# A change to a kernel

A Trainium2 kernel in raw Bass. Each change is traced through the code before it is run; then its result is given, and at the end why.

## The inputs

From the reference program:

~~~python
D_MODEL = 1024
BATCH = 1
SEQ = 2048
DEPTH = 1
DEC_BATCH = 8
DEC_SEQ = 16
PAST_LEN = 128
CHUNK = 64
Q_BLOCK = 128
RMS_EPS = 1e-6
ATTN_WIDTH = D_MODEL // 2
A_HEAD_DIM = 64
A_HEADS = ATTN_WIDTH // (2 * A_HEAD_DIM)
QK_A = A_HEADS * 2 * A_HEAD_DIM
REC_WIDTH = D_MODEL - ATTN_WIDTH
R_HEADS = 4
R_DV = REC_WIDTH // R_HEADS
R_DK = 128
FK_R = R_HEADS * R_DK
SPLITS = list(np.cumsum([QK_A, QK_A, ATTN_WIDTH, FK_R, FK_R, REC_WIDTH])[:].tolist())
IN_COLS = 2 * QK_A + ATTN_WIDTH + 2 * FK_R + 2 * REC_WIDTH
MIX_WIDTH = ATTN_WIDTH + REC_WIDTH
N_GROUPS = 4
EXPERTS_PER_GROUP = 8
N_EXPERTS = N_GROUPS * EXPERTS_PER_GROUP
TOP_K = 2
D_EXPERT = 512
ROW_BLOCK = 128
kernel_name = "hymba_diffattn_hgrn2_hmoe_stream"
F32 = jnp.float32
_drawn_inputs = setup_inputs
def setup_inputs(seed: int = 0) -> dict:
    key = jax.random.key(seed)
    ks = jax.random.split(key, 24)
    nrm = lambda k, s, sc: jax.random.normal(k, s, F32) * sc
    gain = lambda k, s: 1.0 + 0.02 * jax.random.normal(k, s, F32)
    return {
        "x_prompt": nrm(ks[0], (BATCH, SEQ, D_MODEL), 1.0),
        "x_sample": nrm(ks[1], (DEC_BATCH, DEC_SEQ, D_MODEL), 1.0),
        "cache_k": nrm(ks[2], (DEPTH, DEC_BATCH, PAST_LEN, A_HEADS, 2 * A_HEAD_DIM), 1.0),
        "cache_v": nrm(ks[3], (DEPTH, DEC_BATCH, PAST_LEN, A_HEADS, 2 * A_HEAD_DIM), 1.0),
        "state_rec": nrm(ks[4], (DEPTH, DEC_BATCH, R_HEADS, R_DK, R_DV), 0.5),
        "w_in": nrm(ks[5], (DEPTH, D_MODEL, IN_COLS), D_MODEL ** -0.5),
        "lam_q1": nrm(ks[6], (DEPTH, A_HEAD_DIM), 0.1),
        "lam_k1": nrm(ks[7], (DEPTH, A_HEAD_DIM), 0.1),
        "lam_q2": nrm(ks[8], (DEPTH, A_HEAD_DIM), 0.1),
        "lam_k2": nrm(ks[9], (DEPTH, A_HEAD_DIM), 0.1),
        "subln_w": gain(ks[10], (DEPTH, 2 * A_HEAD_DIM)),
        "lb_param": nrm(ks[11], (DEPTH + 1, FK_R), 0.5),
        "gnorm_w": gain(ks[12], (DEPTH, R_DV)),
        "w_out": nrm(ks[13], (DEPTH, MIX_WIDTH, D_MODEL), MIX_WIDTH ** -0.5),
        "norm1_w": gain(ks[14], (DEPTH, D_MODEL)),
        "norm2_w": gain(ks[15], (DEPTH, D_MODEL)),
        "w_group": nrm(ks[16], (DEPTH, D_MODEL, N_GROUPS), D_MODEL ** -0.5),
        "w_router": nrm(ks[17], (DEPTH, D_MODEL, N_EXPERTS), D_MODEL ** -0.5),
        "w_e_gate": nrm(ks[18], (DEPTH, N_EXPERTS, D_MODEL, D_EXPERT), D_MODEL ** -0.5),
        "w_e_up": nrm(ks[19], (DEPTH, N_EXPERTS, D_MODEL, D_EXPERT), D_MODEL ** -0.5),
        "w_e_down": nrm(ks[20], (DEPTH, N_EXPERTS, D_EXPERT, D_MODEL), D_EXPERT ** -0.5),
        "final_w": gain(ks[21], (D_MODEL,)),
    }
def setup_inputs(seed=0):
    import zlib
    import numpy as np
    out = dict(_drawn_inputs(seed))
    spreads = {}
    factors = {'lam_k2': 6.252,
     'subln_w': 2.707,
     'gnorm_w': 12.038,
     'final_w': 7.493,
     'lam_q1': 3.599,
     'norm2_w': 4.285}
    for name, (base, spread) in spreads.items():
        noise = np.random.default_rng([zlib.crc32(name.encode()), seed]).standard_normal(out[name].shape)
        drawn = base * np.exp(spread * noise) if base else spread * noise
        out[name] = __import__('jax').numpy.asarray(drawn.astype(out[name].dtype))
    for name, factor in factors.items():
        out[name] = (out[name] * factor).astype(out[name].dtype)
    return out
~~~

## The kernel

This version passes the check below. Parts that the changes do not touch are left out, as marked.

~~~python
from contextlib import ExitStack
import concourse.bass as bass
from concourse import mybir
P = 128
D = 1024
DC = D // P
SEQ = 2048
NT = SEQ // P
TILES = NT + 1
HEADS = 4
HW = 512
EPS = 1e-6
N_GRP = 4
N_EXP = 32
# ... lines 15 to 17 left out
PAD_ROWS = P // 2
# ... lines 19 to 22 left out
DEC = 16
F32 = mybir.dt.float32
I32 = mybir.dt.int32
U32 = mybir.dt.uint32
# ... lines 27 to 37 left out
        self.eng, self.sem, self.base, self.n = eng, sem, 0, 0
# ... lines 39 to 45 left out
    def after(self, ins):
        ins.then_inc(self.sem, 1)
        self.n += 1
        self.eng.wait_ge(self.sem, self.base + self.n)
# ... lines 50 to 54 left out
    def sem(name):
        held.append(nc.alloc_semaphore(name))
        return held[-1]
# ... lines 58 to 61 left out
def wait(eng, sem, value):
    if not isinstance(value, int) or value > 0:
        eng.wait_ge(sem, value)
# ... lines 65 to 73 left out
def project(nc, dr, consts):
    ident = consts["ident"]
    with ExitStack() as ctx:
        sb = lambda n, s, d=F32: ctx.enter_context(nc.sbuf_tensor(n, s, d))
        ps = lambda n, s, d=F32: ctx.enter_context(nc.psum_tensor(n, s, d))
        sem = stage_semaphores(nc, ctx)
# ... lines 80 to 103 left out
        A = sb("scores_T", [P, HW])
        S = sb("state", [P, HW])
# ... lines 106 to 120 left out
        lps = [ps(f"level_psum{s}", [P, HW]) for s in range(2)]
# ... lines 122 to 125 left out
        x_in = sem("x_loaded")
# ... lines 127 to 142 left out
        block = ctx.enter_context(nc.Block())
# ... lines 144 to 255 left out
            act.wait_ge(consts["sem"], consts["n"])
# ... lines 257 to 356 left out
            dve.wait_ge(consts["sem"], consts["n"])
# ... lines 358 to 525 left out
            def turn(t):
                pe.wait_ge(h_ok, t + 1)
                wait(pe, hT_act, t)
                wait(pe, hT_dve, t)
                for c in range(DC):
                    mm = pe.transpose(hps[:, c // 4, (c % 4) * P:(c % 4 + 1) * P], h[:, c * P:(c + 1) * P], ident[:, :])
                mm.then_inc(hT_ps, 1)
# ... lines 533 to 611 left out
            pe.wait_ge(consts["sem"], consts["n"])
# ... lines 613 to 633 left out
def seg_of(i):
    return [(4 * s, min(4, i + 1 - 4 * s)) for s in range(i // 4 + 1)]
def attend(nc, dr, consts):
    ident = consts["ident"]
    scale = 64 ** -0.5
    NSEG = [len(seg_of(i)) for i in range(NT)]
    BASE = [sum(NSEG[:i]) for i in range(NT)]
    PER_HEAD = sum(NSEG)
    with ExitStack() as ctx:
        sb = lambda n, s, d=F32: ctx.enter_context(nc.sbuf_tensor(n, s, d))
        ps = lambda n, s, d=F32: ctx.enter_context(nc.psum_tensor(n, s, d))
        sem = stage_semaphores(nc, ctx)
        q = sb("att_q", [P, NT, HW])
# ... lines 647 to 653 stand in the diff
        zsum = sb("seg_sum", [P, 2, 2, 4])
        fac = sb("seg_factor", [P, 2, 2, 4])
# ... lines 656 to 659 left out
        sps = [ps(f"score_psum{s}", [P, 2, HW]) for s in range(2)]
# ... lines 661 to 666 left out
        nM_ok, ef_ok, w_ok = sem("row_max_ready"), sem("seg_factor_exp"), sem("weights_ready")
# ... lines 668 to 673 stand in the diff
        def _(sp):
            for n, name in enumerate(("lam_q1", "lam_k1", "lam_q2", "lam_k2")):
                sp.dma_start(lamv[:, n, :], dr[name].to_broadcast([P, 64])).then_inc(lam_in, 16)
            for g in range(4):
                c = slice(4 * g, 4 * g + 4)
                sp.dma_start(q[:, c, :], dr["z"][QA][c].rearrange("t p d -> p t d")).then_inc(q_in[g], 16)
                sp.dma_start(k[:, c, :], dr["z"][KT][c].rearrange("t p d -> p t d")).then_inc(k_in[g], 16)
                sp.dma_start(v[:, c, :], vp[c].rearrange("t p d -> p t d")).then_inc(v_in[g], 16)
            att = dr["att"]
            with sp.Fori(0, HEADS) as h:
                for i in range(NT):
                    sp.wait_ge(o_ok, h * NT + i + 1)
# ... lines 686 to 691 stand in the diff
            act.sem_inc(wt_sb, 2)
            act.wait_ge(lam_e, 1)
            nc.scalar.activation(lamd[:, 0:2], lamd[:, 2:4], ACT.Exp).then_inc(lam_e, 1)
            def expo(h, i, s):
# ... lines 696 to 705 stand in the diff
                act.wait_ge(nM_ok, h * NT + i + 1)
                for c in range(2):
                    ins = nc.scalar.activation(fac[:, i % 2, c, 0:NSEG[i]], nmax[:, i % 2, c, 0:NSEG[i]], ACT.Exp,
                                               scale=-1.0, bias=tot[:, i % 2, c:c + 1])
                ins.then_inc(ef_ok, 1)
            def copy_T(h, i, s):
                n = h * PER_HEAD + BASE[i] + s
                kw = seg_of(i)[s][1]
                act.wait_ge(tg_ps, n + 1)
                act.wait_ge(pv, n + 1)
# ... lines 716 to 735 stand in the diff
            tt, ts, stt = nc.vector.tensor_tensor, nc.vector.tensor_scalar, nc.vector.scalar_tensor_tensor
            red = nc.vector.tensor_reduce
            dve.sem_inc(o_free, 2)
            dve.wait_ge(lam_in, 64)
            chain.after(tt(lamv[:, 0:4:2, :], lamv[:, 0:4:2, :], lamv[:, 1:4:2, :], ALU.mult))
            red(lamd[:, 2:4], lamv[:, 0:4:2, :], AX.X, ALU.add).then_inc(lam_e, 1)
# ... lines 742 to 747 left out
            def maps(h, i):
                if i % 4 == 0:
                    dve.wait_ge(q_in[i // 4], 16)
                if i >= 2:
                    dve.wait_ge(s_ps, h * PER_HEAD + BASE[i - 1])
                for c in range(2):
                    r = slice(64 * c, 64 * c + 64)
                    ins = ts(qz[r, i % 2, c, :], q[r, i, bass.ds(h * P, P)], scale, None, ALU.mult)
                ins.then_inc(qz_ok, 1)
            def seg_max(h, i, s):
                n = h * PER_HEAD + BASE[i] + s
                kw = seg_of(i)[s][1]
# ... lines 760 to 763 left out
                red(nmax[:, i % 2, :, s:s + 1], sp_[:, :, 0:kw * P], AX.X, ALU.max, negate=True).then_inc(m_ok, 1)
            def row_max(h, i):
                dve.wait_ge(m_ok, h * PER_HEAD + BASE[i] + NSEG[i])
                red(tot[:, i % 2, 0:2], nmax[:, i % 2, :, 0:NSEG[i]], AX.X, ALU.min).then_inc(nM_ok, 1)
            def factors(h, i):
                n, b = NSEG[i], i % 2
                dve.wait_ge(ef_ok, h * NT + i + 1)
                dve.wait_ge(e_ok, h * PER_HEAD + BASE[i] + n + 2)
                chain.after(tt(zsum[:, b, :, 0:n], zsum[:, b, :, 0:n], fac[:, b, :, 0:n], ALU.mult))
                chain.after(red(tot[:, b, 2:4], zsum[:, b, :, 0:n], AX.X, ALU.add))
                chain.after(nc.vector.reciprocal(tot[:, b, 4:6], tot[:, b, 2:4]))
# ... lines 775 to 819 stand in the diff
                if s == 0:
# ... lines 821 to 824 left out
                for c in range(2):
                    mm = pe.matmul(sps[(BASE[i] + s) % 2][:, c, 0:kw * P], qz[:, i % 2, c, :],
                                   k[:, k0:k0 + kw, bass.ds(h * P, P)], start=True, stop=True)
                mm.then_inc(s_ps, 1)
            def turn(h, i, s):
                n = h * PER_HEAD + BASE[i] + s
                k0, kw = seg_of(i)[s]
                pe.wait_ge(w_ok, n + 1)
# ... lines 833 to 839 stand in the diff
                    pe.sem_inc(wt_tile, 1)
            def weighted(h, i, s):
                n = h * PER_HEAD + BASE[i] + s
                k0, kw = seg_of(i)[s]
                if s == 0:
                    if i % 4 == 0:
                        pe.wait_ge(v_in[i // 4], 16)
                    if i >= 2:
                        pe.wait_ge(o_ok, h * NT + i - 1)
                pe.wait_ge(wt_sb, n + 3)
                for b in range(kw):
                    mm = pe.matmul(ops[i % 2][:, 0:P], wT[:, (BASE[i] + s) % 2, b * P:(b + 1) * P],
                                   v[:, k0 + b, bass.ds(h * P, P)], start=(s == 0 and b == 0),
# ... lines 853 to 872 stand in the diff
    WIN = P + DEC
    with ExitStack() as ctx:
        sb = lambda n, s, d=F32: ctx.enter_context(nc.sbuf_tensor(n, s, d))
        ps = lambda n, s, d=F32: ctx.enter_context(nc.psum_tensor(n, s, d))
        sem = stage_semaphores(nc, ctx)
# ... lines 878 to 892 left out
        sps = ps("smp_score_psum", [P, 2, HW])
# ... lines 894 to 900 left out
        o_ps, o_ok, o_out = sem("smp_o_in_psum"), sem("smp_o_ready"), sem("smp_o_stored")
        block = ctx.enter_context(nc.Block())
        @block.sync
        def _(sp):
            for n, name in enumerate(("lam_q1", "lam_k1", "lam_q2", "lam_k2")):
                sp.dma_start(lamv[:, n, :], dr[name].to_broadcast([P, 64])).then_inc(lam_in, 16)
            sp.dma_start(q[:, :], dr["z"][QA][NT]).then_inc(new_in, 16)
            sp.dma_start(kn[:, :], dr["z"][KT][NT]).then_inc(new_in, 16)
            sp.dma_start(vn[:, :], dr["v_sample"].rearrange("l b t h d -> (l b t) (h d)")).then_inc(new_in, 16)
            sp.dma_start(kc[:, :, :], dr["cache_k"].rearrange("l b t h d -> t (l b) (h d)")).then_inc(kc_in, 16)
            sp.dma_start(vc[:, :, :], dr["cache_v"].rearrange("l b t h d -> t (l b) (h d)")).then_inc(vc_in, 16)
            sp.wait_ge(o_ok, HEADS)
            sp.dma_start(dr["att"][NT], orow[:, :]).then_inc(o_out, 16)
            sp.wait_ge(o_out, 16)
        @block.gpsimd
        def _(pool):
            chain = Chain(pool, pool_step)
            chain.after(pool.memset(hide[:, :], 0.0))
            own = hide[:, P:2 * P].rearrange("p (b r) -> p b r", r=DEC)
            chain.after(pool.affine_select(out=own, in_=own, compare_op=ALU.is_ge, fill=HIDDEN, base=0,
                                           pattern=[[-DEC, DEC_B], [0, DEC]], channel_multiplier=1))
            pool.affine_select(out=own, in_=own, compare_op=ALU.is_ge, fill=HIDDEN, base=DEC - 1,
                               pattern=[[DEC, DEC_B], [0, DEC]], channel_multiplier=-1).then_inc(hide_ok, 1)
        @block.scalar
        def _(act):
            act.wait_ge(lam_e, 1)
            nc.scalar.activation(lamd[:, 0:2], lamd[:, 2:4], ACT.Exp).then_inc(lam_e, 1)
            for h in range(HEADS):
                act.wait_ge(kT_ps, h + 1)
                nc.scalar.copy(kcT[:, h % 2, :, :].rearrange("p b t -> p (b t)"),
                               kps[:, :, :].rearrange("p a n -> p (a n)")).then_inc(kT_ok, 1)
                act.wait_ge(m_ok, h + 1)
                for c in range(2):
                    ins = nc.scalar.activation(s_sb[:, c, :], s_sb[:, c, :], ACT.Exp, bias=nM[:, c:c + 1], accum_out=zs[:, c:c + 1])
                ins.then_inc(e_ok, 1)
        @block.vector
        def _(dve):
# ... lines 938 to 953 left out
            for h in range(HEADS):
                hc = slice(h * P, (h + 1) * P)
                wait(dve, s_ps, h)
                for c in range(2):
# ... lines 958 to 960 left out
                    ins = ts(own, q[r, hc].rearrange("p (b r) -> p b r", r=DEC), scale, None, ALU.mult)
                ins.then_inc(qz_ok, 1)
                dve.wait_ge(s_ps, h + 1)
                for c in range(2):
                    ins = tt(s_sb[:, c, :], sps[:, c, 0:2 * P], hide[:, :], ALU.add)
# ... lines 966 to 971 left out
                stt(out=s_sb[:, 0, :], in0=s_sb[:, 0, :], scalar=rz[:, 0:1], in1=s_sb[:, 1, :], op0=ALU.mult,
                    op1=ALU.add).then_inc(w_ok, 1)
# ... lines 974 to 980 left out
        def _(pe):
# ... lines 982 to 1007 left out
                mm.then_inc(o_ps, 1)
# ... lines 1009 to 1014 stand in the diff
        sem = stage_semaphores(nc, ctx)
        wo = sb("w_out_sb", [P, DC, D])
        wr = sb("w_router_sb", [P, DC, LOGITS])
        n2 = sb("norm2_row", [P, D])
# ... lines 1019 to 1049 left out
        full = sb("entry_there", [P, N_EXP, TILES])
        rank = sb("entry_rank", [P, N_EXP * TILES])
        en_of = sb("entry_number", [P, N_EXP * TILES])
        ee_of = sb("entry_expert", [P, N_EXP, TILES])
        th_of = sb("entry_start", [P, TILES])
# ... lines 1055 to 1060 stand in the diff
        lps = ps("logit_psum", [P, HW])
        rps = ps("rank_psum", [P, 2, N_EXP])
# ... lines 1063 to 1069 left out
        gm_ok, ge_ok, ev_ok, ee_ok = sem("group_max"), sem("group_exp"), sem("expert_top2"), sem("gate_exp")
# ... lines 1071 to 1076 stand in the diff
        h2 = dr["h2"][0:TILES * P].rearrange("(t p) d -> t p d", p=P)
        STEPS = TILES + 2
        def steps(eng, step, chain=None, per_step=0):
# ... lines 1080 to 1093 left out
        def _(sp):
            sp.sem_inc(h_free, 2)
            def load(t, u):
                wait(sp, y_ok, t - 1)
                sp.dma_start(m[:, u, 0:HW], row(dr["att"], t)).then_inc(m_in[u], 16)
                sp.dma_start(m[:, u, HW:D], row(dr["rec"], t)).then_inc(m_in[u], 16)
                src = dr["x_sample"].rearrange("b t d -> (b t) d") if isinstance(t, int) and t == NT else row(xp, t)
                sp.dma_start(x[:, u, :], src).then_inc(m_in[u], 16)
            def step(t, u):
                if there(t):
                    load(t, u)
                if isinstance(t, int) and t == 0:
                    sp.dma_start(sub[:, :], dr["subln_w"].to_broadcast([P, P])).then_inc(rows_in, 16)
                    sp.dma_start(wo[:, :, :], dr["w_out"].rearrange("l (c p) n -> p (l c) n", p=P)).then_inc(wo_in, 16)
                    sp.dma_start(n2[:, :], dr["norm2_w"].to_broadcast([P, D])).then_inc(rows_in, 16)
# ... lines 1109 to 1121 left out
        def _(pool):
            chain = Chain(pool, pool_step)
            kw = dict(allow_small_or_imprecise_dtypes=True)
            chain.after(pool.iota(init[:, :, :], [[0, 5], [1, P]], base=2 * TILES * P, channel_multiplier=0))
            pool.dma_start(dr["table"].rearrange("(a b) r o -> a (b r o)", b=5), init[:, :, :].rearrange("a b r -> a (b r)")).then_inc(tab_out, 16)
# ... lines 1127 to 1142 left out
            pool.sem_inc(sc_free, 2)
            pool.wait_ge(tab_out, 16)
            def step(t, u):
                if there(t - 2):
                    pool.wait_ge(pos_ok, t)
                    pool.sem_inc(pool_stand, 1)
                    for c in range(2):
                        pool.indirect_dma_start(
                            out=dr["table"].rearrange("a r o -> (a r) o"),
                            out_offset=bass.IndirectOffsetOnAxis(ap=posi[:, u, c:c + 1], axis=0),
                            in_=slot_now[:, u, c:c + 1], in_offset=None).then_inc(sc_out, 16)
                    pool.wait_ge(sc_out, 32 * (t - 1))
                    pool.sem_inc(sc_free, 1)
# ... lines 1156 to 1161 stand in the diff
            eps = consts["eps"][:, 0:1]
            def att_stats(t, u):
                act.wait_ge(m_in[u], 48 * ((t - u) // 2) + 48 if isinstance(t, int) else (t - u) * 24 + 48)
                for hd in range(HEADS):
# ... lines 1166 to 1189 left out
            act.wait_ge(consts["sem"], consts["n"])
# ... lines 1191 to 1193 left out
        def _(dve):
            chain = Chain(dve, dve_step)
            tt, ts, stt = nc.vector.tensor_tensor, nc.vector.tensor_scalar, nc.vector.scalar_tensor_tensor
            red, cp = nc.vector.tensor_reduce, nc.vector.tensor_copy
            def mix(t, u):
                dve.wait_ge(ar_ok, t + 1)
                for hd in range(HEADS):
                    c = slice(hd * P, (hd + 1) * P)
                    ins = stt(out=m[:, u, c], in0=m[:, u, c], scalar=ast[:, u, 8 + hd:9 + hd], in1=sub[:, :], op0=ALU.mult, op1=ALU.mult)
# ... lines 1203 to 1240 left out
            def positions(t, u):
# ... lines 1242 to 1246 left out
                for c in range(2):
                    ins = tt(hit[:, c, :], oh[:, u, c, :], place[:, :], ALU.mult)
# ... lines 1249 to 1251 left out
                cp(slot_now[:, u, :], slot[:, bass.ds(t, 1), :].rearrange("p o c -> p (o c)")).then_inc(pos_ok, 1)
            slot_now = keep["slot_now"]
            def step(t, u):
                if there(t):
                    dve.wait_ge(mT_ps, t + 1)
                    cp(mT[:, u, 4:8, :].rearrange("p c t -> p (c t)"), mps[:, 1, :]).then_inc(mT_dve, 1)
# ... lines 1258 to 1263 left out
                if there(t - 1):
                    dve.wait_ge(hT_ps, t)
                    cp(hT[:, 4:8, :].rearrange("p c t -> p (c t)"), hps[:, 1, :]).then_inc(hT_dve, 1)
# ... lines 1267 to 1269 left out
            dve.sem_inc(pos_ok, 1)
# ... lines 1271 to 1279 left out
            chain.after(ts(rank[:, :], rank[:, :], me[:, 0:1], None, ALU.is_equal))
            chain.after(tt(one_row[:, :], rank[:, :], en_of[:, :], ALU.mult))
            chain.after(red(lst[:, 0:1], one_row[:, :], AX.X, ALU.add))
            chain.after(tt(one_row[:, :], rank[:, :], ee_of[:, :, :].rearrange("p e j -> p (e j)"), ALU.mult))
# ... lines 1284 to 1293 stand in the diff
                pe.wait_ge(mix_ok, t + 1)
                wait(pe, mT_act, t)
                wait(pe, mT_dve, t)
                for c in range(DC):
                    mm = pe.transpose(mps[:, c // 4, (c % 4) * P:(c % 4 + 1) * P], m[:, u, c * P:(c + 1) * P], ident[:, :])
# ... lines 1299 to 1336 left out
            pe.wait_ge(rows_in, 64)
# ... lines 1338 to 1349 stand in the diff
        ps = lambda n, s, d=F32: ctx.enter_context(nc.psum_tensor(n, s, d))
# ... lines 1351 to 1357 stand in the diff
        sg = sb("silu_gate", [P, D_EXP])
        a = sb("hidden", [P, D_EXP])
        aT = sb("hidden_T", [P, 2, FC, P])
        out = sb("block_out", [P, 2, D])
        xps = ps("block_rows_T_psum", [P, 2, HW])
        gps, ups = ps("gate_psum", [P, D_EXP]), ps("up_psum", [P, D_EXP])
# ... lines 1364 to 1378 stand in the diff
        def _(sp):
            n = load(sp, trips[0:1, 0:1], 1, MAXT)
# ... lines 1381 to 1439 stand in the diff
            def copy_x(b, u):
                act.wait_ge(x_ps, b + 1)
# ... lines 1442 to 1446 left out
            def copy_a(b, u):
# ... lines 1448 to 1455 stand in the diff
                copy_out(b - 1, 1 - u)
# ... lines 1457 to 1469 left out
        def _(dve):
            chain = Chain(dve, step_)
            tt, ts, cp = nc.vector.tensor_tensor, nc.vector.tensor_scalar, nc.vector.tensor_copy
            n = load(dve, trips[0:1, 0:1], 1, MAXT)
            def copy_x(b, u):
                dve.wait_ge(x_ps, b + 1)
                cp(xT[:, u, 4:8, :].rearrange("p c t -> p (c t)"), xps[:, 1, :]).then_inc(x_dve, 1)
            def hidden(b):
                dve.wait_ge(eg_ok, b + 1)
                chain.after(ts(sg[:, :], sg[:, :], 1.0, None, ALU.add))
                chain.after(nc.vector.reciprocal(sg[:, :], sg[:, :]))
                chain.after(tt(sg[:, :], gps[:, :], sg[:, :], ALU.mult))
                dve.wait_ge(u_ps, b + 1)
# ... lines 1483 to 1490 stand in the diff
                copy_out(b - 1, 1 - u)
# ... lines 1492 to 1503 left out
        def _(pe):
            n = load(pe, trips[0:1, 0:1], 1, MAXT)
            def turn_x(b, u):
                half = b // 2 if isinstance(b, int) else None
                pe.wait_ge(x_in[u], 16 * half + 16 if half is not None else (b - u) * 8 + 16)
# ... lines 1509 to 1512 left out
                mm.then_inc(x_ps, 1)
            def in_count(b, u):
                return 16 * (b // 2) + 16 if isinstance(b, int) else (b - u) * 8 + 16
            def gate_up(b, u):
                pe.wait_ge(x_act, b + 1)
                pe.wait_ge(x_dve, b + 1)
                wait(pe, a_ok, b)
                pe.wait_ge(g_in[u], in_count(b, u))
                for c in range(DC):
                    mm = pe.matmul(gps[:, :], xT[:, u, c, :], wg[:, u, c, :], start=(c == 0), stop=(c == DC - 1))
                mm.then_inc(g_ps, 1)
                pe.wait_ge(u_in[u], in_count(b, u))
                for c in range(DC):
                    mm = pe.matmul(ups[:, :], xT[:, u, c, :], wu[:, u, c, :], start=(c == 0), stop=(c == DC - 1))
                mm.then_inc(u_ps, 1)
            def turn_a(b, u):
                pe.wait_ge(a_ok, b + 1)
                wait(pe, aT_ok, b)
                for c in range(FC):
                    mm = pe.transpose(aps[:, c * P:(c + 1) * P], a[:, c * P:(c + 1) * P], ident[:, :])
                mm.then_inc(a_ps, 1)
            def down(b, u):
                pe.wait_ge(aT_ok, b + 1)
                pe.wait_ge(d_in[u], in_count(b, u))
                wait(pe, d_act, b)
                wait(pe, d_dve, b)
                for half in range(2):
                    for c in range(FC):
                        mm = pe.matmul(dps[:, half, :], aT[:, u, c, :], wd[:, u, c, half * HW:(half + 1) * HW],
                                       start=(c == 0), stop=(c == FC - 1))
                mm.then_inc(d_ps, 1)
            def blk(b, u):
                gate_up(b, u)
# ... lines 1546 to 1551 stand in the diff
            turn_a(0, 0)
            blk(1, 1)
            blk(2, 0)
            with pe.Fori(1, n) as i:
                blk(i * 2 + 1, 1)
                blk(i * 2 + 2, 0)
            down(n * 2, 0)
def finish(nc, dr, consts, keep):
    y, gates = keep["y"], keep["gates"]
    with ExitStack() as ctx:
        sb = lambda n, s, d=F32: ctx.enter_context(nc.sbuf_tensor(n, s, d))
        sem = stage_semaphores(nc, ctx)
# ... lines 1564 to 1569 left out
        y_ok, r_ok, o_ok, o_out = sem("moe_added"), sem("final_rstd"), sem("out_ready"), [sem(f"out_stored{u}") for u in range(2)]
        act_step, dve_step = sem("p6_act_step"), sem("p6_dve_step")
        block = ctx.enter_context(nc.Block())
        moe = dr["moe"][0:2 * TILES * P].rearrange("(t p c) d -> t p (c d)", p=P, c=2)
        yp = dr["y_prompt"].rearrange("b (t p) d -> (b t) p d", p=P)
        @block.sync
        def _(sp):
            def load(t):
                wait(sp, y_ok, t - 3)
                sp.dma_start(e[:, t % 4, :, :].rearrange("p c d -> p (c d)"), moe[t]).then_inc(e_in[t % 4], 16)
            sp.dma_start(fw[:, :], dr["final_w"].to_broadcast([P, D])).then_inc(fw_in, 16)
# ... lines 1581 to 1591 left out
        def _(act):
            chain = Chain(act, act_step)
            for t in range(TILES):
                act.wait_ge(y_ok, t + 1)
                chain.after(nc.scalar.activation(junk[:, :], y[:, t, :], ACT.Square, accum_out=st[:, t, 0:1]))
                chain.after(nc.scalar.activation(st[:, t, 1:2], st[:, t, 0:1], ACT.Ln, scale=1.0 / D, bias=consts["eps"][:, 0:1]))
                nc.scalar.activation(st[:, t, 2:3], st[:, t, 1:2], ACT.Exp, scale=-0.5).then_inc(r_ok, 1)
        @block.vector
        def _(dve):
            chain = Chain(dve, dve_step)
            stt = nc.vector.scalar_tensor_tensor
            dve.wait_ge(fw_in, 16)
            def add(t):
                dve.wait_ge(e_in[t % 4], 16 * (t // 4) + 16)
                chain.after(stt(out=y[:, t, :], in0=e[:, t % 4, 0, :], scalar=gates[:, t, 0:1], in1=y[:, t, :], op0=ALU.mult, op1=ALU.add))
                stt(out=y[:, t, :], in0=e[:, t % 4, 1, :], scalar=gates[:, t, 1:2], in1=y[:, t, :], op0=ALU.mult, op1=ALU.add).then_inc(y_ok, 1)
            add(0)
            for t in range(TILES):
# ... lines 1610 to 1612 left out
                wait(dve, o_out[t % 2], 16 * (t // 2))
                stt(out=o[:, t % 2, :], in0=y[:, t, :], scalar=st[:, t, 2:3], in1=fw[:, :], op0=ALU.mult, op1=ALU.mult).then_inc(o_ok, 1)
def make_consts(nc, ctx):
    sb = lambda n, s, d=F32: ctx.enter_context(nc.sbuf_tensor(n, s, d))
    sem = lambda n: ctx.enter_context(nc.semaphore(n))
    c = {"ident": sb("ident", [P, P]), "eps": sb("eps_col", [P, 1])}
    c["sem"] = sem("consts_ready")
    c["zeroed"] = sem("consts_zeroed")
    with nc.Block() as block:
        @block.gpsimd
        def _(g):
            g.memset(c["ident"][:, :], 0.0).then_inc(c["zeroed"], 1)
            g.memset(c["eps"][:, :], EPS).then_inc(c["sem"], 1)
            g.wait_ge(c["zeroed"], 1)
            g.affine_select(out=c["ident"][:, :], in_=c["ident"][:, :], compare_op=ALU.not_equal, fill=1.0,
                            base=0, pattern=[[-1, P]], channel_multiplier=1).then_inc(c["sem"], 1)
    c["n"] = 2
    return c
def build(nc, dr):
# ... lines 1632 to 1634 left out
    dr["table"] = nc.dram_tensor("scratch_table", [N_EXP * TILES + 1, P, 1], U32, kind="Internal").ap()
    dr["h2"] = nc.dram_tensor("scratch_h2", [TILES * P + PAD_ROWS, D], F32, kind="Internal").ap()
    dr["moe"] = nc.dram_tensor("scratch_moe", [2 * (TILES * P + PAD_ROWS), D], F32, kind="Internal").ap()
    with ExitStack() as ctx:
        consts = make_consts(nc, ctx)
        project(nc, dr, consts)
# ... lines 1641 to 1647 stand in the diff
        finish(nc, dr, consts, keep)
# ... lines 1649 to 1660 left out
    arrays, dr = {}, {}
# ... lines 1662 to 1666 left out
        dr[name] = nc.dram_tensor(f"in_{name}", a.shape, _mybir.dt.from_np(a.dtype), kind="ExternalInput").ap()
    for name, shape in _OUTS:
        dr[name] = nc.dram_tensor(f"out_{name}", shape, _mybir.dt.float32, kind="ExternalOutput").ap()
# ... lines 1670 to 1672 left out
~~~

## The check

Each version is built for the chip and then run in the instruction-level simulator with its race detector on. The run must end, and the outputs must be finite and agree with the reference within bounds. A version can fail by a data race, a semaphore race, a deadlock, NaN or inf, wrong values, a read of memory that it has not written, or a refusal by the build. The simulator fills memory that was never written with NaN and refuses most reads of bytes that still belong to an earlier tile.

## Change 1, to the kernel above

~~~diff
--- before.py
+++ after.py
@@ -647,7 +647,7 @@
         k = sb("att_k", [P, NT, HW])
         v = sb("att_v", [P, NT, HW])
         qz = sb("q_by_map", [P, 2, 2, P])
-        pr = sb("probs", [P, 2, 2, SEQ])
+        pr = sb("probs", [P, 3, 2, SEQ])
         wT = sb("weights_T", [P, 2, HW])
         o = sb("att_o", [P, 2, P])
         nmax = sb("neg_max", [P, 2, 2, 4])
@@ -668,6 +668,7 @@
         tg_ps, wt_sb, pv, wt_tile = sem("weights_T_in_psum"), sem("weights_T_copied"), sem("pv_done"), sem("probs_used")
         o_ok, o_free = sem("att_o_ready"), sem("att_o_free")
         att_out = [sem(f"att_stored{s}") for s in range(2)]
+        fac_ok, w1_ok, stand = sem("factors_ready"), sem("second_map_weighed"), sem("p2_pool_stand")
         block = ctx.enter_context(nc.Block())
         vp = dr["v_prompt"].rearrange("l b (t p) h d -> (l b t) p (h d)", p=P)
         @block.sync
@@ -686,6 +687,16 @@
                     sp.dma_start(att[i][:, bass.ds(h * P, P)], o[:, i % 2, :]).then_inc(att_out[i % 2], 16)
                     sp.wait_ge(att_out[i % 2], (h * (NT // 2) + i // 2) * 16 + 16)
                     sp.sem_inc(o_free, 1)
+        @block.gpsimd
+        def _(pool):
+            with pool.Fori(0, HEADS) as h:
+                for i in range(NT):
+                    pool.wait_ge(fac_ok, h * NT + i + 1)
+                    for s in range(NSEG[i]):
+                        k0, kw = seg_of(i)[s]
+                        p1 = pr[:, i % 3, 1, k0 * P:(k0 + kw) * P]
+                        pool.sem_inc(stand, 1)
+                        pool.tensor_scalar(p1, p1, fac[:, i % 2, 1, s:s + 1], 1.0, ALU.mult, ALU.mult).then_inc(w1_ok, 1)
         @block.scalar
         def _(act):
             act.sem_inc(e_ok, 2)
@@ -696,10 +707,11 @@
                 n = h * PER_HEAD + BASE[i] + s
                 k0, kw = seg_of(i)[s]
                 if s == 0:
-                    act.wait_ge(wt_tile, h * NT + i + 1)
+                    if i >= 3:
+                        act.wait_ge(wt_tile, h * NT + i - 2)
                 act.wait_ge(m_ok, n + 1)
                 for c in range(2):
-                    ins = nc.scalar.activation(pr[:, i % 2, c, k0 * P:(k0 + kw) * P], sps[(BASE[i] + s) % 2][:, c, 0:kw * P],
+                    ins = nc.scalar.activation(pr[:, i % 3, c, k0 * P:(k0 + kw) * P], sps[(BASE[i] + s) % 2][:, c, 0:kw * P],
                                                ACT.Exp, bias=nmax[:, i % 2, c, s:s + 1], accum_out=zsum[:, i % 2, c, s:s + 1])
                 ins.then_inc(e_ok, 1)
             def factor(h, i):
@@ -716,20 +728,20 @@
                 r = (BASE[i] + s) % 2
                 nc.scalar.copy(wT[:, r, 0:kw * P], tps[r][:, 0:kw * P]).then_inc(wt_sb, 1)
             with act.Fori(0, HEADS) as h:
-                for i in range(NT + 1):
+                for i in range(NT + 2):
                     cur = NSEG[i] if i < NT else 0
-                    old = NSEG[i - 1] if i else 0
+                    old = NSEG[i - 2] if i >= 2 else 0
                     if cur:
                         expo(h, i, 0)
-                    if old:
-                        factor(h, i - 1)
                     if cur > 1:
                         expo(h, i, 1)
                     for s in range(max(cur - 2, old)):
                         if s < old:
-                            copy_T(h, i - 1, s)
+                            copy_T(h, i - 2, s)
                         if s + 2 < cur:
                             expo(h, i, s + 2)
+                    if cur:
+                        factor(h, i)
         @block.vector
         def _(dve):
             chain = Chain(dve, dve_step)
@@ -775,45 +787,46 @@
                 chain.after(tt(tot[:, b, 2:4], tot[:, b, 4:6], coef[:, :], ALU.mult))
                 for c in range(2):
                     ins = ts(fac[:, b, c, 0:n], fac[:, b, c, 0:n], tot[:, b, 2 + c:3 + c], None, ALU.mult)
-                chain.after(ins)
+                ins.then_inc(fac_ok, 1)
             def weigh(h, i, s):
-                b = i % 2
+                b, r = i % 2, i % 3
                 k0, kw = seg_of(i)[s]
                 c = slice(k0 * P, (k0 + kw) * P)
-                chain.after(ts(pr[:, b, 1, c], pr[:, b, 1, c], fac[:, b, 1, s:s + 1], None, ALU.mult))
-                stt(out=pr[:, b, 0, c], in0=pr[:, b, 0, c], scalar=fac[:, b, 0, s:s + 1], in1=pr[:, b, 1, c],
+                dve.wait_ge(w1_ok, h * PER_HEAD + BASE[i] + s + 1)
+                stt(out=pr[:, r, 0, c], in0=pr[:, r, 0, c], scalar=fac[:, b, 0, s:s + 1], in1=pr[:, r, 1, c],
                     op0=ALU.mult, op1=ALU.add).then_inc(w_ok, 1)
             def out_row(h, i):
                 dve.wait_ge(pv, h * PER_HEAD + BASE[i] + NSEG[i] + 2)
                 dve.wait_ge(o_free, h * NT + i + 1)
                 nc.vector.tensor_copy(o[:, i % 2, :], ops[i % 2][:, 0:P]).then_inc(o_ok, 1)
-            steps = 5 * NT + PER_HEAD + NT
+            steps = 4 * NT + NT
             with dve.Fori(0, HEADS) as h:
                 chain.loop(h, steps)
                 maps(h, 0)
-                for i in range(NT + 1):
+                for i in range(NT + 2):
                     cur = NSEG[i] if i < NT else 0
-                    old = NSEG[i - 1] if i else 0
+                    old = NSEG[i - 2] if i >= 2 else 0
                     if i + 1 < NT:
                         maps(h, i + 1)
                     if cur:
                         seg_max(h, i, 0)
-                    if old:
-                        row_max(h, i - 1)
+                    mid = NSEG[i - 1] if 1 <= i <= NT else 0
+                    if mid:
                         factors(h, i - 1)
-                    for s in range(max(cur - 1, old)):
-                        if s < old:
-                            weigh(h, i - 1, s)
+                    for s in range(max(cur - 1, mid)):
                         if s + 1 < cur:
                             seg_max(h, i, s + 1)
-                    if i >= 2:
-                        out_row(h, i - 2)
+                        if s < mid:
+                            weigh(h, i - 1, s)
+                    if cur:
+                        row_max(h, i)
+                    if i >= 3:
+                        out_row(h, i - 3)
                 out_row(h, NT - 1)
             chain.end_loop(HEADS)
         @block.tensor
         def _(pe):
             pe.sem_inc(pv, 2)
-            pe.sem_inc(wt_tile, 2)
             def scores(h, i, s):
                 n = h * PER_HEAD + BASE[i] + s
                 k0, kw = seg_of(i)[s]
@@ -833,7 +846,7 @@
                 pe.wait_ge(wt_sb, n + 1)
                 for b in range(kw):
                     mm = pe.transpose(tps[(BASE[i] + s) % 2][:, b * P:(b + 1) * P],
-                                      pr[:, i % 2, 0, (k0 + b) * P:(k0 + b + 1) * P], ident[:, :])
+                                      pr[:, i % 3, 0, (k0 + b) * P:(k0 + b + 1) * P], ident[:, :])
                 mm.then_inc(tg_ps, 1)
                 if s == NSEG[i] - 1:
                     pe.wait_ge(tg_ps, n + 1)
@@ -853,20 +866,20 @@
                                    stop=(s == NSEG[i] - 1 and b == kw - 1))
                 mm.then_inc(pv, 1)
             with pe.Fori(0, HEADS) as h:
-                for i in range(NT + 1):
+                for i in range(NT + 2):
                     cur = NSEG[i] if i < NT else 0
-                    old = NSEG[i - 1] if i else 0
+                    old = NSEG[i - 2] if i >= 2 else 0
                     for s in range(min(cur, 2)):
                         scores(h, i, s)
                     for s in range(max(cur - 2, old)):
                         if s < old:
-                            turn(h, i - 1, s)
+                            turn(h, i - 2, s)
                         if s + 2 < cur:
                             scores(h, i, s + 2)
-                        if 0 < s <= old:
-                            weighted(h, i - 1, s - 1)
-                    if old and old >= max(cur - 2, old):
-                        weighted(h, i - 1, old - 1)
+                        if 0 < s < old:
+                            weighted(h, i - 2, s - 1)
+                    if old:
+                        weighted(h, i - 2, old - 1)
 def attend_sample(nc, dr, consts):
     ident = consts["ident"]
     scale = 64 ** -0.5
@@ -1009,6 +1022,7 @@
 def mix_and_route(nc, dr, consts, keep):
     ident = consts["ident"]
     y, gates, work, trips = keep["y"], keep["gates"], keep["work"], keep["trips"]
+    slot_all, tok_all = keep["slot_all"], keep["tok_all"]
     with ExitStack() as ctx:
         sb = lambda n, s, d=F32: ctx.enter_context(nc.sbuf_tensor(n, s, d))
         ps = lambda n, s, d=F32: ctx.enter_context(nc.psum_tensor(n, s, d))
@@ -1055,6 +1069,9 @@
         one_row = sb("one_row", [P, N_EXP * TILES])
         me = sb("list_place", [P, 1])
         lst = sb("block_list", [P, 4])
+        blk_at = sb("block_queue_row", [P, 1], U32)
+        blk_rows = sb("block_queue_rows", [P, P], U32)
+        blk = sb("block_queue_floats", [P, P])
         mps = ps("mix_T_psum", [P, 2, HW])
         yps = ps("y_psum", [P, 2, HW])
         hps = ps("h2_T_psum", [P, 2, HW])
@@ -1071,6 +1088,7 @@
         both_ok, rk_ps, pos_ok, sc_free = sem("one_hots_ready"), sem("ranks_in_psum"), sem("positions_ready"), sem("positions_free")
         sc_out = sem("table_scattered")
         stand, pool_stand = sem("dve_stand"), sem("pool_stand")
+        blk_in, blk_ok, blk_ps = sem("block_rows_loaded"), sem("block_rows_as_floats"), sem("block_rows_in_psum")
         lst_ok, lst_ps, zero_ok = sem("list_ready"), sem("list_in_psum"), sem("zero_rows_ready")
         block = ctx.enter_context(nc.Block())
         xp = dr["x_prompt"].rearrange("b (t p) d -> (b t) p d", p=P)
@@ -1156,6 +1174,9 @@
             slot_now = posi[:, :, :]
             slot_now = keep["slot_now"]
             steps(pool, step)
+            pool.wait_ge(lst_ok, 1)
+            pool.indirect_dma_start(out=blk_rows[:, :], out_offset=None, in_=dr["table"].rearrange("a r o -> a (r o)"),
+                                    in_offset=bass.IndirectOffsetOnAxis(ap=blk_at[:, :], axis=0)).then_inc(blk_in, 16)
         @block.scalar
         def _(act):
             chain = Chain(act, act_step)
@@ -1284,10 +1305,16 @@
             chain.after(red(lst[:, 1:2], one_row[:, :], AX.X, ALU.add))
             chain.after(ts(lst[:, 3:4], me[:, :], lst[:, 2:3], float(N_EXP * TILES), ALU.is_gt, ALU.mult))
             chain.after(tt(lst[:, 0:1], lst[:, 0:1], lst[:, 3:4], ALU.add))
-            ts(lst[:, 2:3], lst[:, 2:3], 0.5, -0.25, ALU.mult, ALU.add).then_inc(lst_ok, 1)
+            chain.after(ts(lst[:, 2:3], lst[:, 2:3], 0.5, -0.25, ALU.mult, ALU.add))
+            cp(blk_at[:, :], lst[:, 0:1]).then_inc(lst_ok, 1)
             dve.wait_ge(lst_ps, 1)
-            cp(work[:, :, :], lps[0:1, 0:2 * P].rearrange("p (a n) -> p a n", a=2))
-            chain.after(cp(trips[:, :], lps[0:1, 2 * P:2 * P + 1]))
+            cp(work[:, :], lps[0:1, 0:P])
+            chain.after(cp(trips[:, :], lps[0:1, P:P + 1]))
+            dve.wait_ge(blk_in, 16)
+            cp(blk[:, :], blk_rows[:, :]).then_inc(blk_ok, 1)
+            dve.wait_ge(blk_ps, 1)
+            chain.after(cp(slot_all[:, :], lps[:, 2 * P:3 * P]))
+            ts(tok_all[:, :], slot_all[:, :], 0.5, -0.25, ALU.mult, ALU.add)
         @block.tensor
         def _(pe):
             def turn_mix(t, u):
@@ -1338,12 +1365,14 @@
             pe.wait_ge(iota_ok, 1)
             steps(pe, step)
             pe.wait_ge(lst_ok, 1)
-            for c in range(3):
-                mm = pe.matmul(lps[0:1, c * P:(c + 1) * P], lst[:, c:c + 1], ident[:, :], start=True, stop=True)
+            for c in range(2):
+                mm = pe.matmul(lps[0:1, c * P:(c + 1) * P], lst[:, c + 1:c + 2], ident[:, :], start=True, stop=True)
             mm.then_inc(lst_ps, 1)
+            pe.wait_ge(blk_ok, 1)
+            pe.transpose(lps[:, 2 * P:3 * P], blk[:, :], ident[:, :]).then_inc(blk_ps, 1)
 def experts(nc, dr, consts, keep):
     ident = consts["ident"]
-    work, trips = keep["work"], keep["trips"]
+    work, trips, slot_all, tok_all = keep["work"], keep["trips"], keep["slot_all"], keep["tok_all"]
     FC = D_EXP // P
     with ExitStack() as ctx:
         sb = lambda n, s, d=F32: ctx.enter_context(nc.sbuf_tensor(n, s, d))
@@ -1351,7 +1380,7 @@
         sem = stage_semaphores(nc, ctx)
         wg, wu = sb("w_gate_sb", [P, 2, DC, D_EXP]), sb("w_up_sb", [P, 2, DC, D_EXP])
         wd = sb("w_down_sb", [P, 2, FC, D])
-        slots = sb("block_slots", [P, 4], U32)
+        slots = sb("block_slots", [P, 2], U32)
         toks = sb("block_tokens", [P, 2], U32)
         xg = sb("block_rows", [P, 2, D])
         xT = sb("block_rows_T", [P, 2, DC, P])
@@ -1364,15 +1393,17 @@
         aps = ps("hidden_T_psum", [P, HW])
         dps = ps("down_psum", [P, 2, HW])
         g_in, u_in, d_in = ([sem(f"w_{n}_loaded{u}") for u in range(2)] for n in ("gate", "up", "down"))
-        s_in, x_in, o_out = sem("slots_loaded"), [sem(f"rows_gathered{u}") for u in range(2)], sem("rows_scattered")
+        slot_ok, x_in, o_out = sem("slots_ready"), [sem(f"rows_gathered{u}") for u in range(2)], [sem(f"rows_scattered{u}") for u in range(2)]
         tok_ok, x_ps, x_act, x_dve = sem("tokens_ready"), sem("rows_T_in_psum"), sem("rows_T_half0"), sem("rows_T_half1")
         g_ps, u_ps, eg_ok, a_ok = sem("gate_in_psum"), sem("up_in_psum"), sem("gate_exp_ready"), sem("hidden_ready")
-        a_ps, aT_ok, d_ps, d_act, d_dve, o_free = (sem("hidden_T_in_psum"), sem("hidden_T_ready"), sem("down_in_psum"),
-                                                  sem("out_half0"), sem("out_half1"), sem("out_free"))
+        a_ps, aT_ok, d_ps, d_act, d_dve = (sem("hidden_T_in_psum"), sem("hidden_T_ready"), sem("down_in_psum"),
+                                           sem("out_half0"), sem("out_half1"))
         step_ = sem("p5_dve_step")
         stand = sem("p5_pool_stand")
         block = ctx.enter_context(nc.Block())
         MAXT = (N_BLOCKS - 1) // 2
+        def out_count(b, u):
+            return 16 * (b // 2) if isinstance(b, int) else (b - u) * 8
         def load(eng, src, lo, hi):
             return eng.value_load(src, min_val=lo, max_val=hi)
         @block.sync
@@ -1381,59 +1412,61 @@
             wgv = dr["w_e_gate"].rearrange("l e (c p) f -> (l e) p c f", p=P)
             wuv = dr["w_e_up"].rearrange("l e (c p) f -> (l e) p c f", p=P)
             wdv = dr["w_e_down"].rearrange("l e (c p) d -> (l e) p c d", p=P)
-            def weights(b, u):
-                e = load(sp, work[0:1, 1, bass.ds(b, 1)], 0, N_EXP - 1)
-                pick = lambda v: v[bass.ds(e, 1)].rearrange("o p c n -> (o p) c n")
+            def gate_up(b, u):
+                e = load(sp, work[0:1, bass.ds(b, 1)], 0, N_EXP - 1)
                 wait(sp, u_ps, b - 1)
-                sp.dma_start(wg[:, u, :, :], pick(wgv)).then_inc(g_in[u], 16)
-                sp.dma_start(wu[:, u, :, :], pick(wuv)).then_inc(u_in[u], 16)
-                wait(sp, d_ps, b - 1)
-                sp.dma_start(wd[:, u, :, :], pick(wdv)).then_inc(d_in[u], 16)
-            weights(0, 0)
-            weights(1, 1)
-            weights(2, 0)
+                for v, w, arrived in ((wgv, wg, g_in), (wuv, wu, u_in)):
+                    sp.dma_start(w[:, u, :, :], v[bass.ds(e, 1)].rearrange("o p c n -> (o p) c n")).then_inc(arrived[u], 16)
+            def down(b, u):
+                e = load(sp, work[0:1, bass.ds(b, 1)], 0, N_EXP - 1)
+                wait(sp, d_ps, b)
+                sp.dma_start(wd[:, u, :, :], wdv[bass.ds(e, 1)].rearrange("o p c n -> (o p) c n")).then_inc(d_in[u], 16)
+            gate_up(0, 0)
+            down(0, 0)
+            gate_up(1, 1)
+            down(1, 1)
+            gate_up(2, 0)
             with sp.Fori(1, n) as i:
-                weights(i * 2 + 1, 1)
-                weights(i * 2 + 2, 0)
+                down(i * 2, 0)
+                gate_up(i * 2 + 1, 1)
+                down(i * 2 + 1, 1)
+                gate_up(i * 2 + 2, 0)
+            down(n * 2, 0)
         @block.gpsimd
         def _(pool):
             n = load(pool, trips[0:1, 0:1], 1, MAXT)
-            table = dr["table"]
+            col = lambda ap, b: ap[:, bass.ds(b, 1)]
             def gather(b, u):
-                r = load(pool, work[0:1, 0, bass.ds(b, 1)], 0, N_EXP * TILES)
-                if not isinstance(b, int):
-                    pass
-                pool.dma_start(slots[:, 2 * u:2 * u + 1], table[bass.ds(r, 1)].rearrange("a r o -> (a r) o")).then_inc(s_in, 16)
-                pool.wait_ge(s_in, 16 * b + 16)
-                pool.sem_inc(stand, 1)
-                pool.tensor_scalar(toks[:, u:u + 1], slots[:, 2 * u:2 * u + 1], 0.5, -0.25, ALU.mult, ALU.add).then_inc(tok_ok, 1)
+                wait(pool, x_ps, b - 1)
+                pool.tensor_copy(toks[:, u:u + 1], col(tok_all, b)).then_inc(tok_ok, 1)
                 pool.wait_ge(tok_ok, b + 1)
-                wait(pool, x_ps, b - 1)
                 pool.sem_inc(stand, 1)
                 pool.indirect_dma_start(out=xg[:, u, :], out_offset=None, in_=dr["h2"],
                                         in_offset=bass.IndirectOffsetOnAxis(ap=toks[:, u:u + 1], axis=0)).then_inc(x_in[u], 16)
             def scatter(b, u):
+                wait(pool, o_out[u], out_count(b, u))
+                pool.tensor_copy(slots[:, u:u + 1], col(slot_all, b)).then_inc(slot_ok, 1)
+                pool.wait_ge(slot_ok, b + 1)
                 pool.wait_ge(d_act, b + 1)
                 pool.wait_ge(d_dve, b + 1)
                 pool.sem_inc(stand, 1)
-                pool.indirect_dma_start(out=dr["moe"], out_offset=bass.IndirectOffsetOnAxis(ap=slots[:, 2 * u:2 * u + 1], axis=0),
-                                        in_=out[:, u, :], in_offset=None).then_inc(o_out, 16)
-                pool.wait_ge(o_out, 16 * b + 16)
-                pool.sem_inc(o_free, 1)
-            pool.sem_inc(o_free, 2)
+                pool.indirect_dma_start(out=dr["moe"], out_offset=bass.IndirectOffsetOnAxis(ap=slots[:, u:u + 1], axis=0),
+                                        in_=out[:, u, :], in_offset=None).then_inc(o_out[u], 16)
             gather(0, 0)
             gather(1, 1)
+            gather(2, 0)
             scatter(0, 0)
-            gather(2, 0)
+            gather(3, 1)
             scatter(1, 1)
-            gather(3, 1)
             with pool.Fori(1, n) as i:
+                gather(i * 2 + 2, 0)
                 scatter(i * 2, 0)
-                gather(i * 2 + 2, 0)
+                gather(i * 2 + 3, 1)
                 scatter(i * 2 + 1, 1)
-                gather(i * 2 + 3, 1)
             scatter(n * 2, 0)
             pool.wait_ge(x_in[1], n * 16 + 16)
+            pool.wait_ge(o_out[0], n * 16 + 16)
+            pool.wait_ge(o_out[1], n * 16)
         @block.scalar
         def _(act):
             n = load(act, trips[0:1, 0:1], 1, MAXT)
@@ -1448,8 +1481,8 @@
                 act.wait_ge(a_ps, b + 1)
                 nc.scalar.copy(aT[:, u, :, :].rearrange("p c t -> p (c t)"), aps[:, :]).then_inc(aT_ok, 1)
             def copy_out(b, u):
-                act.wait_ge(d_ps, b + 1)
-                act.wait_ge(o_free, b + 1)
+                act.wait_ge(d_ps, b + 2)
+                wait(act, o_out[u], out_count(b, u))
                 nc.scalar.copy(out[:, u, 0:HW], dps[:, 0, :]).then_inc(d_act, 1)
             def blk(b, u):
                 gate(b)
@@ -1483,8 +1516,8 @@
                 wait(dve, a_ps, b)
                 tt(a[:, :], ups[:, :], sg[:, :], ALU.mult).then_inc(a_ok, 1)
             def copy_out(b, u):
-                dve.wait_ge(d_ps, b + 1)
-                dve.wait_ge(o_free, b + 1)
+                dve.wait_ge(d_ps, b + 2)
+                wait(dve, o_out[u], out_count(b, u))
                 cp(out[:, u, HW:D], dps[:, 1, :]).then_inc(d_dve, 1)
             def blk(b, u):
                 hidden(b)
@@ -1546,6 +1579,7 @@
                 down(b - 1, 1 - u)
                 turn_x(b + 1, 1 - u)
                 turn_a(b, u)
+            pe.sem_inc(d_ps, 1)
             turn_x(0, 0)
             gate_up(0, 0)
             turn_x(1, 1)
@@ -1641,7 +1675,8 @@
         attend(nc, dr, consts)
         attend_sample(nc, dr, consts)
         sb = lambda n, s, d=F32: ctx.enter_context(nc.sbuf_tensor(n, s, d))
-        keep = {"y": sb("y_rows", [P, TILES, D]), "gates": sb("gates", [P, TILES, 2]), "work": sb("work_list", [1, 2, P], I32),
+        keep = {"y": sb("y_rows", [P, TILES, D]), "gates": sb("gates", [P, TILES, 2]), "work": sb("work_list", [1, P], I32),
+                "slot_all": sb("block_slots_all", [P, P], U32), "tok_all": sb("block_tokens_all", [P, P], U32),
                 "trips": sb("loop_trips", [1, 1], I32), "slot_now": sb("slot_now", [P, 2, 2], U32)}
         mix_and_route(nc, dr, consts, keep)
         experts(nc, dr, consts, keep)
~~~

### Trace

1. Hunks in order.
- `pr` grows to `[P, 3, 2, SEQ]`.
- New semaphores `fac_ok`, `w1_ok`, `stand`.
- New GpSimd block scales `pr[:, i % 3, 1]` by `fac[:, i % 2, 1]`.
- `expo` waits `wt_tile` only for `i >= 3`; slot `i % 3`.
- ScalarE loop: `NT + 2` trips, `copy_T` of tile i-2, `factor(h, i)` last.
- VectorE: `factors` ends on `fac_ok`; `weigh` waits `w1_ok`; `steps` is 80; loop reordered.
- TensorE: `pe.sem_inc(wt_tile, 2)` removed; `turn` reads slot `i % 3`; `turn` and `weighted` take tile i-2.
- `mix_and_route`: `blk_at`, `blk_rows`, `blk`, three semaphores, a gather from `table`, a transpose into `lps[:, 2P:3P]`, writes of `slot_all` and `tok_all`.
- `experts`: `slots` is `[P, 2]`, `o_out` is per slot, `o_free` is gone, split weight loads, `d_ps` offset by 1, gather ahead of scatter.
- `keep`: `work` is `[1, P]`, plus two U32 tiles.

2. Space in `attend`. `q`, `k`, `v` take 32 KiB each, `pr` 48 KiB, `wT` 4, `qz` 2, `o` 1: about 151 KiB. The Trainium skill, "SBUF — State Buffer", gives about 208 KiB usable, far above that.

3. Semaphore number. `attend` gains three, `mix_and_route` three, and `experts` trades `s_in`, `o_free`, one `o_out` for `slot_ok` and two `o_out`. The full lists are left out, so no total can be formed.

4. `chain.loop(h, steps)`. Before: `factors` had 5 chain steps and `weigh` 1 per segment. After: `factors` has 4 (three printed, plus `tt(tot[:, b, 2:4], ...)`), `weigh` none. `4 * NT + NT` keeps the extra `NT`; where does it come from? `seg_max` has lines 760 to 763 left out, a term that the change does not touch in either formula. The removed terms, `NT` and `PER_HEAD`, match the removed `chain.after` calls.

5. Counts. `NSEG` is 1,1,1,1,2,2,2,2,3,3,3,3,4,4,4,4; `PER_HEAD` = 40. `wt_tile` now gains 16 a head from 0.

6. `pr` reuse within a head. `expo(h, i, 0)` writes slot `i % 3`, last read by `turn(h, i-3)`. After that turn `wt_tile` = 16h + i - 2, the value waited for. For i = 3, h = 0: 1, raised by `turn(0, 0)` in trip 2. Closed.

7. `pr` reuse across heads, where i = 0, 1, 2 have no wait. Tile 0 takes slot 0 (last tile 15), tile 1 slot 1 (tile 13), tile 2 slot 2 (tile 14). ScalarE's trip 17 of head h runs `copy_T(h, 15, 3)` behind `act.wait_ge(tg_ps, n + 1)` with n + 1 = 40h + 40, the last transpose of the head. `expo(h+1, 0, 0)` follows in ScalarE's stream, so that wait covers all three slots.

8. `fac` across three engines. `factor(h, i)` rewrites `fac[:, i % 2]` after `nM_ok >= 16h + i + 1`, raised by `row_max(h, i)` in VectorE trip i. The last readers are `weigh(h, i-2, s)` in trip i-1 and the GpSimd scaling of tile i-2, which `weigh` waited for through `w1_ok`. `row_max(h, i)` waits `m_ok` of `seg_max(h, i, ·)`, and `seg_max(h, i, 0)` stands after those `weigh` calls on VectorE's in-order queue. The write is behind both readers.

9. `weigh` reads `fac[:, b, 0]` without its old `chain.after`. The path is `fac_ok`, GpSimd, `w1_ok`, `dve.wait_ge(w1_ok, ...)`; `fac_ok` hangs on the c = 1 instruction, the later of the two. GpSimd reads `p1` after `fac_ok`, and `factors` waited `e_ok >= ... + n + 2`. All operands lie in SBUF, legal for GpSimd.

10. `zsum`, `nmax`, `tot`, slot `i % 2`. `expo(h, i, 0)` writes `zsum` after `m_ok` from `seg_max(h, i, 0)`, which follows `factors(h, i-2)` of trip i-1. `seg_max(h, i)` overwrites `nmax` that `factor(h, i-2)` read; `factors(h, i-2)` waited `ef_ok >= 16h + i - 1`. `row_max(h, i)` writes `tot[0:2]` after the same wait.

11. Cycle search, trip 12 (cur 4, mid 3, old 3). VectorE: `seg_max(12,0)`, `factors(11)`, then `seg_max(12,1)`, `weigh(11,0)`, `seg_max(12,2)`. `scores(12,2)` follows `turn(10,0)`, needing `w_ok` from trip 11, and reuses a score bank behind `expo(12,0)`, whose `wt_tile >= 10` came in trip 11. `copy_T(10,s)` waits `pv >= n + 1`, that is `weighted` of segment n-2, issued before `turn` of segment n. `weighted(h, i-2, 0)` in trip i waits `o_ok >= 16h + i - 3`, tile i-4, copied in VectorE trip i-1. `out_row` covers tiles 0 to 14 in trips 3 to 17, then 15. With `0 < s < old` and the final call, each segment is weighted once. No cycle appears.

12. Gather from `table`. `pool.wait_ge(sc_out, 32 * (t - 1))` in the last step, t = 18, awaits 544 = 17 × 32, all scatters; `tab_out` was awaited earlier. `blk_at` is written before `lst_ok`. Its values are entry numbers or 544, inside 545 rows; the summing lines for `rank` are partly left out.

13. Bank of `lps`. The transpose waits `blk_ok`, raised after `chain.after(cp(trips, ...))`, so VectorE's reads of that bank are over; `cp(slot_all, ...)` waits `blk_ps`. The new column order gives expert in `0:P`, trips at `P`, matching `work` and `trips`. Slot values reach about 2·17·128 + 127 = 4479, exact in fp32. `tok_all` repeats the U32 arithmetic 0.5·s − 0.25 on VectorE: s = 6 gives 2.75, s = 7 gives 3.25, both 3 under rounding to nearest. The Trainium skill does not say how the conversion rounds; `trips` relies on the same offset through a VectorE copy.

14. `d_ps` offset. After TensorE's `down(b)` the value is b + 2, which `copy_out` awaits. SyncE's `wait(sp, d_ps, b)` needs `down(b-2)`, the last reader of `wd[:, u]`. For b = 1 it waits 1, met by the bare `sem_inc` alone. `gate_up(3)` needs `u_ps >= 2`, independent of `down(2)`'s wait for `down(0)`. The last `down(n * 2, 0)` serves block 2n.

15. `out`, `slots`, `toks`. `out_count(2, 0)` = 16, scatter 0 done; `out_count(3, 1)` = 16. Both `copy_out` and the `slots` rewrite wait on it, and each `o_out[u]` has one DMA in flight. `toks[:, u]` is rewritten after `x_ps >= b - 1`, which implies `x_in[u]` of gather b-2. `gather(2)` needs `turn_x(1)`, `gather(3)` needs `turn_x(2)`, which follows `down(0)` and needs no scatter. `copy_out(2)` needs scatter 0, already issued. Final waits: n+1 even scatters, n odd ones, n+1 odd gathers, all matching.

16. Weighing. No printed line gives a certain fault. The riskiest new access is the unwaited write of `pr` at i = 0, closed by `act.wait_ge(tg_ps, n + 1)` in `copy_T(h, 15, 3)`; next is the `fac` rewrite of step 8, resting on VectorE's queue order. Residual risk lies in semaphore supply and U32 conversion on VectorE. The forecast is a pass.

Verdict before the run: it passes the check (chance of passing: 62 in 100).

### Result

The version failed with a data race.

~~~text
RaceCondition: Single-core race (core 0)
WRITE(scratch_moe) without proper synchronization with prior op WRITE(scratch_moe) that updates rows_scattered0 to 16, but this WRITE only waited on rows_scattered0 >= 0 since its last clear or decrement (156 increments before that are not counted). Both are SDMA packets (numbered per (queue, engine) ring, over the whole run, in the order their producers registered them): prior is packet #39 on SWDGE queue 0 (qPoolDynamic) engine 15; current is packet #41 on SWDGE queue 0 (qPoolDynamic) engine 15: same ring (engine 15), but no packet from #39 up to (not including) #41 carries DMB or WB, and a  [cut]
Prior Instruction I-7440 :  PL DMACopy out=[dt.float32@scratch_moe_set:[[1024, 4480], [1, 1024]]] in=[dt.float32@block_out_set:[[2048, 128], [1, 1024]], dt.uint32@block_slots_set:[[2, 128], [1, 1]], R[Pool_last_index_7438]] queue=qPoolDynamic mode=Copy oob_is_err=True cce_op=AluOpType.bypass single_packet=False ant_dge_precooked=False  update:S[rows_scattered0]+=16
Current Instruction I-7455 :  PL DMACopy out=[dt.float32@scratch_moe_set:[[1024, 4480], [1, 1024]]] in=[dt.float32@block_out_set+1024:[[2048, 128], [1, 1024]], dt.uint32@block_slots_set+1:[[2, 128], [1, 1]], R[Pool_last_index_7453]] queue=qPoolDynamic mode=Copy oob_is_err=True cce_op=AluOpType.bypass single_packet=False ant_dge_precooked=False  update:S[rows_scattered1]+=16
~~~

## Trying a fix

The prior line, I-7440, is scatter(0, 0), packet #39, raising rows_scattered0 to 16. The current line, I-7455, is scatter(1, 1), packet #41 of the same ring, raising rows_scattered1. The message is cut after naming the missing barriers. Both write dr["moe"], and a later write is not ordered after an earlier one. out_count(1, 1) is 0, so block 1 waits on no scatter. The rows can coincide: pool.iota fills every unused table place r with 4352 + r. The change set this off by removing pool.wait_ge(o_out, 16 * b + 16). Later blocks wait only for b-2. A repair must order scatter b after scatter b-1. out_count(b + 1, 1 - u) counts that slot: 0, 16, 16, 32 for b = 0 to 3. Waiting before the DMA keeps the early gathers; the final waits already cover the last scatters.

~~~diff
--- before.py
+++ after.py
@@ -1448,4 +1448,5 @@
                 pool.tensor_copy(slots[:, u:u + 1], col(slot_all, b)).then_inc(slot_ok, 1)
                 pool.wait_ge(slot_ok, b + 1)
+                wait(pool, o_out[1 - u], out_count(b + 1, 1 - u))
                 pool.wait_ge(d_act, b + 1)
                 pool.wait_ge(d_dve, b + 1)
~~~

Each scatter now follows the full completion of the one before it, in the loop as well: (b + u) * 8 gives 16i for b = 2i and 16i + 16 for b = 2i + 1. The awaited DMA was issued earlier on the same queue, so no cycle arises, and the next increment of that semaphore comes after the wait. No space or semaphore is added. A value error hidden behind the race is the main remaining risk. Chance of passing: 86 in 100.

The patched version passed the check.

The pass confirms that ordering `scatter(b)` after `scatter(b - 1)` removes the race; the patched version was not run on a chip. The patch cures the fault for the check. It gives up the overlap of two scatters that the per-slot `o_out` allowed, and keeps the early gathers and the copy into `slots` ahead of the new wait. That two blocks meet in one row, the tries take from the `iota`.

## Why change 1 failed

The rule comes from the Trainium skill, "DMA: Bandwidth & Descriptors": DMAs through one queue or engine do not order their writes, and the ordering a kernel has is the full completion count. Before the change, the wait for `16 * b + 16` after each scatter kept only one in flight.

`finish` reads only `dr["moe"][0:2 * TILES * P]`, and the pad rows start at 2 · TILES · P. A chip's outputs are therefore likely unharmed, provided the real slots are unique (not run).

On a chip. Only the checker objects to this; by the code and the pages no harm to the result on a chip follows (not run).

The trace in hindsight. Step 15 went wrong: "each `o_out[u]` has one DMA in flight". That is true per semaphore, but two scatters into `dr["moe"]` can then be in flight together. The step checked the sources `out` and `slots` and not the shared destination. It evaluated `out_count` for b = 2 and 3 and skipped b = 1.

Step 1 noted "`o_free` is gone" without listing the removed wait on `o_out`. Step 13 computed 4479 but did not link it to the pad rows that the printed `iota` gives to the unused places of every block. Step 16's "No printed line gives a certain fault" therefore did not hold.

Step 15 also miscounts the gathers. `wait(pool, x_ps, b - 1)` makes `gather(2)` need `turn_x(0)` and `gather(3)` need `turn_x(1)`, not `turn_x(1)` and `turn_x(2)`. That error has no bearing on the race, and the patched version leaves those waits as they were.

Step 14 calls `gate_up(3)` independent of `down(2)`'s wait for `down(0)`. Its own wait is on `u_ps`, but in SyncE's stream `down(i * 2, 0)` stands before `gate_up(i * 2 + 1, 1)`, so its loads are issued only after that wait. No cycle follows, since TensorE's `down(0)` does not need the weights of block 3.

To carry over. When a change splits a DMA completion semaphore per buffer slot or removes the wait after an indirect scatter, check what orders consecutive scatters into the same DRAM tensor, starting with the first pair, where the count may be 0. Check also whether padding indices make their destination rows coincide.
